# A change to a kernel

A Trainium2 kernel in raw Bass. Each change is traced through the code before it is run; then its result is given, and at the end why.

## The inputs

From the reference program:

~~~python
D_MODEL = 1024
BATCH = 1
SEQ = 512
DEPTH = 2
CHUNK = 64
Q_BLOCK = 128
ROPE_THETA = 10000.0
NORM_EPS = 1e-6
A_HEADS = 4
A_QK_DIM = 64
A_V_DIM = 2 * A_QK_DIM
B_HEADS = 8
B_Q_RANK = 256
B_KV_RANK = 128
B_NOPE_DIM = 64
B_ROPE_DIM = 32
B_V_DIM = 64
C_HEADS = 16
C_HEAD_DIM = 64
C_WIDTH = C_HEADS * C_HEAD_DIM
A_Q_COLS = A_HEADS * 2 * A_QK_DIM
A_V_COLS = A_HEADS * A_V_DIM
AB_IN_SPLITS = (A_Q_COLS, A_Q_COLS, A_V_COLS, B_Q_RANK, B_KV_RANK, B_ROPE_DIM)
AB_IN_DIM = sum(AB_IN_SPLITS)
AB_OUT_DIM = A_HEADS * A_V_DIM + B_HEADS * B_V_DIM
D_FF = ((8 * D_MODEL // 3 + 255) // 256) * 256
N_EVEN = (DEPTH + 1) // 2
N_ODD = DEPTH // 2
kernel_name = "hybrid_diff_mla_stickbreak_trunk"
_drawn_inputs = setup_inputs
def setup_inputs(seed: int = 0) -> dict:
    key = jax.random.key(seed)
    keys = list(jax.random.split(key, 32))
    def dense(shape, fan_in):
        return jax.random.normal(keys.pop(), shape, jnp.float32) * fan_in ** -0.5
    def gain(shape):
        return 1.0 + 0.02 * jax.random.normal(keys.pop(), shape, jnp.float32)
    return {
        "x": jax.random.normal(keys.pop(), (BATCH, SEQ, D_MODEL), jnp.float32),
        "norm_mix": gain((DEPTH, D_MODEL)),
        "norm_ffn": gain((DEPTH, D_MODEL)),
        "ab_w_in": dense((N_EVEN, D_MODEL, AB_IN_DIM), D_MODEL),
        "a_q_norm": gain((N_EVEN, A_QK_DIM)),
        "a_k_norm": gain((N_EVEN, A_QK_DIM)),
        "a_lambda": 0.1 * jax.random.normal(keys.pop(), (N_EVEN, 4, A_QK_DIM), jnp.float32),
        "a_out_norm": gain((N_EVEN, A_V_DIM)),
        "b_q_a_norm": gain((N_EVEN, B_Q_RANK)),
        "b_w_q_b": dense((N_EVEN, B_Q_RANK, B_HEADS * (B_NOPE_DIM + B_ROPE_DIM)), B_Q_RANK),
        "b_kv_a_norm": gain((N_EVEN, B_KV_RANK)),
        "b_w_kv_b": dense((N_EVEN, B_KV_RANK, B_HEADS * (B_NOPE_DIM + B_V_DIM)), B_KV_RANK),
        "b_q_nope_norm": gain((N_EVEN, B_NOPE_DIM)),
        "b_q_rope_norm": gain((N_EVEN, B_ROPE_DIM)),
        "b_k_nope_norm": gain((N_EVEN, B_NOPE_DIM)),
        "b_k_rope_norm": gain((N_EVEN, B_ROPE_DIM)),
        "ab_w_out": dense((N_EVEN, AB_OUT_DIM, D_MODEL), AB_OUT_DIM),
        "c_w_in": dense((N_ODD, D_MODEL, 3 * C_WIDTH), D_MODEL),
        "c_w_out": dense((N_ODD, C_WIDTH, D_MODEL), C_WIDTH),
        "ffn_w_gate": dense((DEPTH, D_MODEL, D_FF), D_MODEL),
        "ffn_w_up": dense((DEPTH, D_MODEL, D_FF), D_MODEL),
        "ffn_w_down": dense((DEPTH, D_FF, D_MODEL), D_FF),
    }
def setup_inputs(seed=0):
    import zlib
    import numpy as np
    out = dict(_drawn_inputs(seed))
    spreads = {}
    factors = {'norm_ffn': 3.15,
     'a_q_norm': 4.466,
     'a_k_norm': 5.018,
     'a_out_norm': 4.832,
     'b_q_a_norm': 8.0,
     'b_kv_a_norm': 8.0,
     'b_q_nope_norm': 8.0,
     'b_q_rope_norm': 8.0,
     'b_k_nope_norm': 8.0,
     'b_k_rope_norm': 8.0}
    for name, (base, spread) in spreads.items():
        noise = np.random.default_rng([zlib.crc32(name.encode()), seed]).standard_normal(out[name].shape)
        drawn = base * np.exp(spread * noise) if base else spread * noise
        out[name] = jnp.asarray(drawn.astype(out[name].dtype))
    for name, factor in factors.items():
        out[name] = (out[name] * factor).astype(out[name].dtype)
    return out
~~~

## The kernel

This version passes the check below. Parts that the changes do not touch are left out, as marked.

~~~python
import math
import numpy as np
import concourse.bass as bass
from concourse import mybir
F32 = mybir.dt.float32
F32R = mybir.dt.float32r
ALU = mybir.AluOpType
ACT = mybir.ActivationFunctionType
AX = mybir.AxisListType.X
P = 128
D = 1024
SEQ = 512
KT = D // P
NB = SEQ // P
CHUNK = 64
EPS = 1e-6
THETA = 10000.0
BIG = -1e30
A_HEADS, A_DIM = 4, 64
B_HEADS, B_NOPE, B_ROPE, B_V = 8, 64, 32, 64
B_QK = B_NOPE + B_ROPE
# ... lines 22 to 27 left out
WSLOTS = 3
W_IN = KT * P
W_DOWN = HALF_F * P
# ... lines 31 to 43 left out
TQ = [min(b * P, SEQ - 256) for b in range(NB)]
TW = [SEQ - q for q in TQ]
TO = [sum(TW[:b]) for b in range(NB)]
TWS = sum(TW)
MATS = ["ident", "ones"]
# ... lines 49 to 51 left out
T_M = 0
# ... lines 53 to 69 left out
T_L0 = 484
# ... lines 71 to 78 left out
Z_B = (Z_B0, Z_B1)
# ... lines 80 to 89 left out
def trunk(nc, xt, w_ab, w_in, w_down, mats, masks_a, masks_c, tabs, rows, vecs, out):
    cursor = [nc.sbuf_base]
    def place(name, shape, dt, at=None):
        size = 4 * int(np.prod(shape[1:]))
        off = cursor[0] if at is None else at
        off = (off + 31) // 32 * 32
        t = nc.alloc_sbuf_tensor_at(name, list(shape), dt, offset=off)
        if at is None:
            cursor[0] = off + size
        return t, off + size
    def pair(name, shape, at=None):
        a, end = place(name + "_hi", shape, F32R, at)
        b, end = place(name + "_lo", shape, F32R, None if at is None else end)
        return (a, b), end
    x, _ = place("x", [P, KT, SEQ], F32)
    wraw, _ = place("wraw", [P, WSLOTS, W_DOWN], F32)
# ... lines 106 to 112 stand in the diff
    r0 = cursor[0]
    rstd, _ = place("rstd", [P, SEQ], F32)
    r0 = (r0 + 31) // 32 * 32
    h0 = cursor[0]
    (hhi, hlo), _ = pair("h", [P, KT, SEQ])
    phase0 = cursor[0]
    (mhi, mlo), _ = pair("mixed", [P, KT, SEQ])
# ... lines 120 to 132 stand in the diff
    tbk, _ = place("tbk", [P, NB, 2 * B_ROPE], F32)
    t2, _ = place("t2", [P, 2 * NB * 2 * A_DIM], F32)
    assert cursor[0] <= nc.sbuf_usable_end, cursor[0]
    half = 4 * KT * SEQ
    q0 = phase0 + 2 * half
    assert vb0 == phase0 + 2 * half + 4 * B_HEADS * NB * (B_QK + B_NOPE)
    latn, end = place("latn", [P, NB, LAT], F32, at=phase0 + half // 2)
    assert end <= phase0 + half - 4 * 2 * NB * B_ROPE
    t2b, _ = place("t2b", [P, 2 * NB * B_ROPE], F32, at=phase0 + half - 4 * 2 * NB * B_ROPE)
    lat_sq, end = place("lat_sq", [P, NB, LAT], F32, at=phase0 + half)
    bk_sq, end = place("bk_sq", [P, 2, 4 * B_NOPE], F32, at=phase0 + half + half // 2)
    pj_sq, end = place("pj_sq", [P, SEQ], F32, at=phase0 + 2 * half - 4 * SEQ)
# ... lines 145 to 151 stand in the diff
    assert end <= bq0
    krs, end = place("krs", [P, NB, B_ROPE], F32, at=r0)
    krpad, end = place("krpad", [P, NB, B_QK], F32, at=end)
    assert end <= r0 + 4 * SEQ
    qa, _ = place("qa", [P, 2, NB, 4 * A_DIM], F32, at=phase0)
    ka, _ = place("ka", [P, 2, NB, 4 * A_DIM], F32, at=phase0 + half)
    vsize = 4 * NB * 2 * P
# ... lines 159 to 167 stand in the diff
    sqn, end = place("sqn", [P, 4, SEQ], F32, at=vb0)
    ssum, _ = place("ssum", [P, SEQ], F32, at=end)
    zeros = ptlo
    f_of = (pair("f0", [P, HALF_F, SEQ], at=phase0)[0], pair("f1", [P, HALF_F, SEQ], at=phase0)[0])
    end = phase0 + 2 * 4 * HALF_F * SEQ
    fy, end = place("fy", [P, SEQ], F32, at=end)
    fs, end = place("fs", [P, SEQ], F32, at=end)
    fu, end = place("fu", [P, SEQ], F32, at=end)
    fa, end = place("fa", [P, SEQ], F32, at=end)
    assert end <= vb0
    c0 = phase0 + 2 * 4 * KT * SEQ
    (cqhi, cqlo), end = pair("cq", [P, 2, SEQ], at=c0)
    ck, end = place("ck", [P, 2, SEQ], F32R, at=end)
    cv, end = place("cv", [P, NB, 2, P], F32R, at=end)
    cyq, end = place("cyq", [P, SEQ], F32, at=end)
    cyk, end = place("cyk", [P, SEQ], F32, at=end)
    cyv, end = place("cyv", [P, SEQ], F32, at=end)
    cmats, end = place("cmats", [P, 2, P], F32R, at=end)
    csmask, end = place("csmask", [P, 2, 256], F32R, at=end)
    (cz0, cz0lo), end = pair("cs0", [P, TWS], at=end)
    (cz1, cz1lo), end = pair("cs1", [P, TWS], at=end)
    cshi, cslo = (cz0, cz1), (cz0lo, cz1lo)
    ca0, end = place("ca0", [P, TWS], F32, at=end)
    ca1, end = place("ca1", [P, TWS], F32, at=end)
    ca = (ca0, ca1)
    cs, end = place("cs", [P, TWS], F32, at=end)
    co, _ = place("co", [P, SEQ], F32, at=end)
    assert end + 4 * SEQ <= nc.sbuf_usable_end, end
    crawm, end = place("crawm", [P, 768], F32, at=end - 4 * TWS)
    bank = [nc.alloc_psum_tensor(f"bank{i}", [P, SEQ], F32) for i in range(8)]
    sems = {}
    def S(name):
        if name not in sems:
            sems[name] = nc.alloc_semaphore(name)
        return sems[name]
    def wait(eng, name, value):
        if not isinstance(value, int) or value > 0:
            eng.wait_ge(S(name), value)
    M = {n: mat[:, i, :] for i, n in enumerate(MATS)}
    def v(col, n=1, rows=P):
        return vec[0:rows, col:col + n]
    def tile_at(t, k, rows=slice(0, P)):
# ... lines 210 to 220 left out
    def load_chunk(sp, g, s, src, width):
        wait(sp, "w_lo", g - (WSLOTS - 1))
        sp.dma_start(wraw[:, s, 0:width], src).then_inc(S(f"w_in{s}"), 16)
    def split_hi(act, g, s, use, width=W_IN):
        act.wait_ge(S(f"w_in{s}"), 16 * use)
        wait(act, "chunk_done", g - (WSLOTS - 1))
        nc.scalar.activation(whi[:, s, 0:width], wraw[:, s, 0:width], ACT.Copy).then_inc(S("w_hi"), 1)
# ... lines 228 to 232 left out
    def split_lo(pool, g, s, width):
        pool.wait_ge(S("w_hi"), g + 1)
        nc.gpsimd.tensor_tensor(wlo[:, s, 0:width], wraw[:, s, 0:width], whi[:, s, 0:width],
                                ALU.subtract).then_inc(S("w_lo"), 1)
# ... lines 237 to 276 left out
    def rs_sum_pe(sources, cols, nh, b):
        for i in range(NB):
            for n, (src, rows) in enumerate(sources):
                last = nc.tensor.matmul(bank[b][:, i * nh:(i + 1) * nh], src[0:rows, i * P:(i + 1) * P],
                                        cols[0:rows, :], start=(n == 0), stop=(n == len(sources) - 1))
        last.then_inc(S("rs_sum"), 1)
# ... lines 283 to 317 left out
    def rs_spread_pe(pe, name, b):
        pe.wait_ge(S("rs_root"), ROOT[name] + 1)
        for i in range(NB):
            z = tiny[:, Z_O + i:Z_O + i + 1]
            last = nc.tensor.matmul(bank[b][:, i * P:(i + 1) * P], z.broadcast_to([P, P]), M["ident"], start=True,
                                    stop=True)
        last.then_inc(S("rs_spread"), 1)
# ... lines 325 to 515 left out
    OUT, TRQ, TRK = 5, 3, 4
# ... lines 517 to 520 left out
    def col(t, n=1):
        return tiny[:, t:t + n]
# ... lines 523 to 600 left out
    def lat_lo_dve(dve, k):
        dve.wait_ge(S("l_hi"), k + 1)
        hi, lo = lat_parts(k)
        nc.vector.scalar_tensor_tensor(lo, bank[LAT_BANK[k]][:], v(LAT_V[k]), hi, ALU.mult,
                                       ALU.subtract).then_inc(S("l_lo"), 1)
    def rope_kr_dve(dve):
# ... lines 607 to 616 left out
        nc.vector.tensor_tensor(o, krs[:], tbk[:, :, 0:B_ROPE], ALU.mult).then_inc(S("kr_c"), 1)
        dve.wait_ge(S("kr_c"), 3)
        nc.vector.tensor_tensor(o, o, t, ALU.add).then_inc(S("kr"), 1)
# ... lines 620 to 625 left out
    def kr_hi_act(act):
        act.wait_ge(S("kr_t"), 1)
        r = slice(B_NOPE, B_QK)
        nc.scalar.activation(bkhi[r, :], bank[LAT_BANK[0]][r, :], ACT.Copy).then_inc(S("kr_hi"), 1)
    def kr_lo_dve(dve):
        dve.wait_ge(S("kr_hi"), 1)
        r = slice(B_NOPE, B_QK)
        nc.vector.tensor_tensor(bklo[r, :], bank[LAT_BANK[0]][r, :], bkhi[r, :], ALU.subtract).then_inc(S("kr_lo"), 1)
    KV_BANK = (2, 3, 5)
# ... lines 635 to 639 left out
    def bq_pe(pe, hf, i):
# ... lines 641 to 652 left out
        last.then_inc(S("bq" if i < NB - 1 else "chunk_done"), 1)
    def bkv_pe(pe, hf, i):
# ... lines 655 to 658 left out
        if n >= 3:
            pe.wait_ge(S("bv_lo"), n - 2)
        o, c = bank[KV_BANK[n % 3]][:, 0:BKV_N], slice(i * P, (i + 1) * P)
# ... lines 662 to 665 left out
    def bq_act(act, hf, i):
        n = NB * hf + i
# ... lines 668 to 674 stand in the diff
            act.wait_ge(S("bq_sum"), n - 1)
        nc.scalar.activation(bq_sq[:, i % 2, :], bank[i % 2][:, 0:BQ_N], ACT.Square).then_inc(S("bq_sq"), 1)
    def bq_dve(dve, hf, i):
        dve.wait_ge(S("bq_sq"), NB * hf + i + 1)
        y = bq_sq[:, i % 2, :].rearrange("p (h n) -> p h n", h=4)
        nc.vector.reduce_sum(tiny[:, T_BS + 48 * hf + i:T_BS + 48 * hf + 16:NB], y[:, :, 0:B_NOPE], AX)
        nc.vector.reduce_sum(tiny[:, T_BS + 48 * hf + 32 + i:T_BS + 48 * hf + 48:NB], y[:, :, B_NOPE:B_QK], AX).then_inc(S("bq_sum"), 1)
# ... lines 682 to 689 stand in the diff
    def bkv_dve(dve, hf, i):
        n = NB * hf + i
        b = bank[KV_BANK[n % 3]]
# ... lines 693 to 700 stand in the diff
        dve.wait_ge(S("bq_sum"), NB * hf + NB)
        dve.wait_ge(S("bk_sum"), NB * hf + NB)
        dve.wait_ge(S("rs_root"), ROOT[f"b{hf}"])
        nc.vector.scalar_tensor_tensor(col(T_M, 32), col(T_BS + 48 * hf, 32), 1.0 / B_NOPE, spread(col(T_EPS), [P, 32]),
                                       ALU.mult, ALU.add)
        nc.vector.scalar_tensor_tensor(col(T_M + 32, 16), col(T_BS + 48 * hf + 32, 16), 1.0 / B_ROPE,
                                       spread(col(T_EPS), [P, 16]), ALU.mult, ALU.add).then_inc(S("rs_mean"), 1)
    def b_pair_pool(pool, pr):
        hf, h, z = pr // 2, 2 * pr, Z_B[pr // 2] + 8 * (pr % 2)
        pool.wait_ge(S("rs_root"), ROOT[f"b{hf}"] + 1)
        pool.wait_ge(S("bq_ev"), NB * hf + NB)
        pool.wait_ge(S("bk_ev"), NB * hf + NB)
        wait(pool, "b_rope", 4 * pr)
# ... lines 714 to 722 left out
        nc.gpsimd.tensor_tensor(t[:, :, :, 0:s], q[:, :, :, c + s:B_QK], tab(B_ROPE, s), ALU.mult).then_inc(S("b_rope"), 1)
# ... lines 724 to 726 left out
        nc.gpsimd.tensor_tensor(q[:, :, :, c:B_QK], q[:, :, :, c:B_QK], tab(0, B_ROPE), ALU.mult).then_inc(S("b_rope"), 1)
        pool.wait_ge(S("b_rope"), 4 * pr + 3)
        nc.gpsimd.tensor_tensor(q[:, :, :, c:B_QK], q[:, :, :, c:B_QK], t, ALU.add).then_inc(S("b_rope"), 1)
        pool.wait_ge(S("b_rope"), 4 * pr + 4)
        nc.gpsimd.tensor_tensor(flat(qb, c, B_QK), flat(qb, c, B_QK), root(32, B_ROPE), ALU.mult).then_inc(S("b_qk"), 1)
# ... lines 732 to 740 left out
    def pj_pe(pe, p, c, i):
# ... lines 742 to 750 left out
        for k in range(4):
# ... lines 752 to 754 left out
            nc.tensor.matmul(o, tok(hlo, 4 * c + k, i), whi[:, slot(g), w], start=False, stop=False,
                             skip_group_check=True)
# ... lines 757 to 762 left out
    def qk_act(act, p, t):
        n = 2 * p + t
        act.wait_ge(*at_pj(p, t))
        wait(act, "pj_sum", n)
# ... lines 767 to 769 left out
    def qk_dve(dve, p, t):
# ... lines 771 to 777 left out
        if t == 0:
            dve.wait_ge(S("tabs"), 4)
            wait(dve, "pj_add", p)
# ... lines 781 to 783 left out
        nc.vector.tensor_tensor(o, y, of(0, A_DIM), ALU.mult).then_inc(S("pj_c"), 1)
        nc.vector.reduce_sum(col(t_as(p) + 8 * t, 8), pj_sq[:].rearrange("p (j n) -> p j n", n=A_DIM),
                             AX).then_inc(S("pj_sum"), 1)
    def qk_add_pool(pool, p):
        pool.wait_ge(S("pj_c"), 2 * p + 2)
        dst, _ = qk_of(p)
        o = dst[:, p % 2, :, :].rearrange("p i n -> p (i n)")
        nc.gpsimd.tensor_tensor(o, o, t2[:], ALU.add).then_inc(S("pj_add"), 1)
    def k_scale_pool(pool, p):
        pool.wait_ge(S("pj_add"), p + 1)
# ... lines 794 to 796 left out
        nc.gpsimd.tensor_tensor(o, o, spread(z, [P, 16, A_DIM]), ALU.mult).then_inc(S("pj_k"), 1)
    def qk_mean_dve(dve, p):
# ... lines 799 to 802 left out
        nc.vector.scalar_tensor_tensor(col(T_M, 16).rearrange("p (i j) -> p i j", i=NB),
                                       col(t_as(p), 16).rearrange("p (i j) -> p i j", i=NB), 1.0 / n, e, ALU.mult,
                                       ALU.add).then_inc(S("rs_mean"), 1)
# ... lines 806 to 810 left out
    def va_dve(dve, p, t):
        dve.wait_ge(S("va_hi"), NB * (p - 4) + 2 * t + 2)
        for i in (2 * t, 2 * t + 1):
            nc.vector.scalar_tensor_tensor(valo[p - 4][:, i, :], pj_of(i), col(Z_LAT + 3 * NB + i),
                                           vahi[p - 4][:, i, :], ALU.mult, ALU.subtract).then_inc(S("va_lo"), 1)
    PO = (0, 256, 512, 896)
    PT_AT = ((0, 0, SEQ), (SEQ, P, SEQ), (SEQ + 384 + P, P, SEQ))
    V_AT = (0, SEQ, SEQ + 384 + 256, SEQ + 384)
# ... lines 819 to 827 left out
        at, lo, hi = PT_AT[c]
# ... lines 829 to 831 left out
    def b_scores_pe(pe, u):
        pe.wait_ge(S("h_qlo"), u + 1)
# ... lines 834 to 848 stand in the diff
    def b_max_dve(dve, u, c):
# ... lines 850 to 861 left out
    def b_probs_act(act, u, c):
        b, n = B_MAX[c]
        act.wait_ge(S("h_r"), 3 * u + c + 1)
        for j in range(b, b + n):
            nc.scalar.activation(p_of(pn, j), p_of(pn, j), ACT.Copy, scale=col(T_R + j)).then_inc(S("h_p"), 1)
# ... lines 867 to 869 left out
    def b_pt_act(act, u, c):
        act.wait_ge(S("h_t"), 3 * u + c + 1)
        hi, src = pt_parts(pthi, c)
        nc.scalar.activation(hi, src, ACT.Copy).then_inc(S("h_phi"), 1)
    def b_pt_dve(dve, u, c):
        dve.wait_ge(S("h_phi"), 3 * u + c + 1)
        hi, src = pt_parts(pthi, c)
        nc.vector.tensor_tensor(pt_parts(ptlo, c)[0], src, hi, ALU.subtract).then_inc(S("h_plo"), 1)
# ... lines 878 to 898 stand in the diff
        pe.wait_ge(S("b_nope"), 2 * (u // 2) + 2)
        if u:
            pe.wait_ge(S("h_qlo"), u)
        else:
            pe.wait_ge(S("bv_lo"), 2 * NB)
        for i in range(NB):
            last = nc.tensor.transpose(bank[TRQ][0:B_QK, i * P:(i + 1) * P], qb[:, u, i, :], M["ident"])
        last.then_inc(S("h_qt"), 1)
        if u:
            pe.wait_ge(S("h_klo"), u)
# ... lines 909 to 913 left out
    def b_qk_act(act, u):
        act.wait_ge(S("h_qt"), u + 1)
        nc.scalar.activation(bqhi[0:B_QK, :], bank[TRQ][0:B_QK, :], ACT.Copy,
                             scale=tiny[0:B_QK, T_BQ:T_BQ + 1]).then_inc(S("h_qhi"), 1)
        act.wait_ge(S("h_kt"), u + 1)
        nc.scalar.activation(bkhi[0:B_NOPE, :], bank[TRK][0:B_NOPE, :], ACT.Copy,
                             scale=v(V_BK, rows=B_NOPE)).then_inc(S("h_khi"), 1)
    def b_qk_dve(dve, u):
        dve.wait_ge(S("h_qhi"), u + 1)
        nc.vector.scalar_tensor_tensor(bqlo[0:B_QK, :], bank[TRQ][0:B_QK, :], tiny[0:B_QK, T_BQ:T_BQ + 1], bqhi[0:B_QK, :],
                                       ALU.mult, ALU.subtract).then_inc(S("h_qlo"), 1)
        dve.wait_ge(S("h_khi"), u + 1)
        nc.vector.scalar_tensor_tensor(bklo[0:B_NOPE, :], bank[TRK][0:B_NOPE, :], v(V_BK, rows=B_NOPE),
                                       bkhi[0:B_NOPE, :], ALU.mult, ALU.subtract).then_inc(S("h_klo"), 1)
    OF_B = dict(s=3, mx=0, nm=3, e=NB, r=3, p=NB, t=3, phi=3, plo=3)
    def at_a(what, value):
        return S("h_" + what), value + B_HEADS * OF_B.get(what, 1)
# ... lines 931 to 942 stand in the diff
        if b == 2 and u == 0:
# ... lines 944 to 957 stand in the diff
        return col(Z_Q + 16 * (u // 2) + 4 * b + 2 * (u % 2) + j, n)
    def a_max_dve(dve, u, b):
        if b < 2:
            dve.wait_ge(*at_a("s", 5 * u + b + 1))
            nc.vector.reduce_max(col(T_MX + 2 * b, 2), bank[b][:].rearrange("p (j n) -> p j n", j=2),
                                 AX).then_inc(S("h_mx"), 1)
        else:
            for j in range(2):
                dve.wait_ge(*at_a("s", 5 * u + 3 + (j + 1 if b == 3 else 0)))
                last = nc.vector.reduce_max(col(T_MX + 2 * b + j), a_score_of(b, j), AX)
            last.then_inc(S("h_mx"), 1)
        dve.wait_ge(*at_a("mx", NB * u + b + 1))
# ... lines 970 to 973 left out
    def a_exp_act(act, u, b):
        act.wait_ge(*at_a("nm", NB * u + b + 1))
# ... lines 976 to 978 left out
    def a_probs_dve(dve, u, c):
        b, n = B_MAX[c]
        l = col(T_L + 2 * b, 2 * n).rearrange("p (b j) -> p b j", j=2)
        dve.wait_ge(*at_a("e", 8 * u + 2 * (b + n)))
        nc.vector.reciprocal(col(T_R + b, n), l[:, :, 1]).then_inc(S("h_r"), 1)
        dve.wait_ge(*at_a("r", 3 * u + c + 1))
# ... lines 985 to 987 left out
        for k in range(b, b + n):
            nc.vector.scalar_tensor_tensor(p_of(pn, k), p_of(e1, k), col(T_RHO + k), p_of(pn, k), ALU.mult,
                                           ALU.add).then_inc(S("h_p"), 1)
        if c == 2:
            l0 = tiny[:, T_L:T_L + 8:2]
            nc.vector.scalar_tensor_tensor(col(T_L0, NB), l0, EPS, l0, ALU.mult, ALU.mult).then_inc(S("a_l0"), 1)
    def a_ptrans_pe(pe, u):
        pe.wait_ge(*at_a("p", NB * u + NB))
        pt_trans_pe(pe)
    def a_pt_act(act, u, c):
        act.wait_ge(*at_a("t", 3 * u + c + 1))
        hi, src = pt_parts(pthi, c)
        nc.scalar.activation(hi, src, ACT.Copy).then_inc(S("h_phi"), 1)
    def a_pt_dve(dve, u, c):
        dve.wait_ge(*at_a("phi", 3 * u + c + 1))
        hi, src = pt_parts(pthi, c)
        nc.vector.tensor_tensor(pt_parts(ptlo, c)[0], src, hi, ALU.subtract).then_inc(S("h_plo"), 1)
    def a_values_pe(pe, u, kb):
# ... lines 1006 to 1012 stand in the diff
        c = slice(P * (u % 2), P * (u % 2) + P)
        for n, (a, t) in enumerate(((hi, pthi), (hi, ptlo), (lo, pthi))):
            last = nc.tensor.matmul(bank[OUT][:, TQ[kb]:SEQ], a[:, kb, c], t[:, V_AT[kb]:V_AT[kb] + TW[kb]],
                                    start=(kb == 0 and n == 0), stop=(kb == NB - 1 and n == 2))
# ... lines 1017 to 1034 stand in the diff
    def a_qk_act(act, u):
# ... lines 1036 to 1056 stand in the diff
        if u:
            act.wait_ge(*at_a("mlo", u))
        nc.scalar.activation(on[:], bank[OUT][:], ACT.Copy, scale=col(T_OG)).then_inc(S("a_og"), 1)
# ... lines 1060 to 1084 stand in the diff
    def out_step_pe(g, e, b, k, first, start, stop):
        w = slice((4 * e + k) * P, (4 * e + k + 1) * P)
        nc.tensor.matmul(b, whi[:, slot(g), w], mhi[:, first + k, :], start=start, stop=False)
        nc.tensor.matmul(b, whi[:, slot(g), w], mlo[:, first + k, :], start=False, stop=False)
        return nc.tensor.matmul(b, wlo[:, slot(g), w], mhi[:, first + k, :], start=False, stop=stop)
    def ob_pe(pe, u, e):
        g = G_OB + u
        pe.wait_ge(S("w_lo"), g + 1)
        if u == 0 and e == 0:
            pe.wait_ge(S("h_mlo"), B_HEADS)
            pe.wait_ge(S("va_lo"), 2 * NB)
        else:
            pe.wait_ge(S("ob_x"), 2 * u + e)
        for k in range(4):
            last = out_step_pe(g, e, bank[7][:], k, A_HEADS, k == 0, k == 3)
        last.then_inc(S("chunk_done" if e else "ob"), 1)
    def ob_dve(dve, u, e):
# ... lines 1102 to 1106 left out
        nc.vector.tensor_tensor(x[:, d, :], bank[7][:], x[:, d, :], ALU.add).then_inc(S("ob_x"), 1)
    OA_BANK = (6, 7, 2, OUT)
    def oa_pe(pe, d, tiles):
        g, e, b = G_OA + d // 2, d % 2, bank[OA_BANK[d % 4]][:]
        if tiles[0] == 0:
# ... lines 1112 to 1114 left out
            elif d == 0:
                pe.wait_ge(*at_a("mlo", A_HEADS - 1))
            elif d == 1:
                pe.wait_ge(S("ob_x"), KT)
            elif d == 3:
                pe.wait_ge(S("a_og"), A_HEADS)
        if tiles[-1] == A_HEADS - 1:
            pe.wait_ge(*at_a("mlo", A_HEADS))
# ... lines 1123 to 1126 left out
    def oa_dve(dve, d):
# ... lines 1128 to 1131 left out
        nc.vector.tensor_tensor(x[:, d, :], bank[OA_BANK[d % 4]][:], x[:, d, :], ALU.add).then_inc(S("out_x"), 1)
# ... lines 1133 to 1161 left out
        for kb in range(NB):
# ... lines 1163 to 1192 left out
        for kb in range(NB):
# ... lines 1194 to 1221 left out
        for kb in range(NB):
# ... lines 1223 to 1269 left out
    def c_v_act(act, u):
        act.wait_ge(S("c_vt"), u + 1)
        src, hi, _ = c_v_parts()
# ... lines 1273 to 1277 left out
    with nc.Block() as block:
        @block.sync
        def _(sp):
# ... lines 1281 to 1290 left out
            sp.dma_start(rawm[:], masks_a[:, :, :]).then_inc(S("masks_in"), 16)
# ... lines 1292 to 1327 left out
        def _(pool):
# ... lines 1329 to 1363 left out
            for u in range(B_HEADS):
# ... lines 1365 to 1375 left out
                elif u in (2, 4):
                    qk_add_pool(pool, 1 + u // 2)
# ... lines 1378 to 1383 stand in the diff
                norm_pool(pool, 1, d)
                if d % 2:
# ... lines 1386 to 1404 left out
        def _(act):
# ... lines 1406 to 1450 left out
            for u in range(B_HEADS):
                if u in (2, 4):
                    qk_act(act, 1 + u // 2, 1)
# ... lines 1454 to 1460 stand in the diff
                b_exp_act(act, u, 3)
                for c in range(3):
# ... lines 1463 to 1465 left out
                if u < B_HEADS - 1:
                    b_qk_act(act, u + 1)
                else:
# ... lines 1469 to 1474 stand in the diff
                if u in (1, 3):
# ... lines 1476 to 1488 stand in the diff
                a_exp_act(act, u, 2)
                a_exp_act(act, u, 3)
                if u:
                    a_mhi_act(act, u - 1)
                hi_static(act, 22 + u)
                if u < A_HEADS - 1:
# ... lines 1495 to 1500 stand in the diff
            a_mhi_act(act, A_HEADS - 1)
            for d in range(KT):
# ... lines 1503 to 1545 left out
            def c_lower_act(u, j):
                act.wait_ge(S("c_o"), u * 2 + (j + 1))
                nc.scalar.activation(co[C_DIM * j:C_DIM * (j + 1), :], bank[CO][C_DIM:P, :],
                                     ACT.Copy).then_inc(S("c_lower"), 1)
            def cout_act(u, j):
                act.wait_ge(S("c_out"), u * 2 + (j + 1))
                r = slice(C_DIM * j, C_DIM * (j + 1))
                nc.scalar.activation(tile_at(mhi, u, r), as3(co[r, :], u), ACT.Copy).then_inc(S("c_mhi"), 1)
# ... lines 1554 to 1560 left out
            ffn_act(act, 1, None)
        @block.vector
# ... lines 1563 to 1568 stand in the diff
                                    ALU.mult).then_inc(S("lam_prod"), 1)
            nc.vector.tensor_scalar(tiny[:, T_OG:T_OG + 1], v(V_AO), 1.0 - LAM0, None,
# ... lines 1571 to 1583 left out
            nc.vector.tensor_tensor(tiny[:, T_LD:T_LD + 1], tiny[:, T_LE + 1:T_LE + 2], tiny[:, T_LE:T_LE + 1],
                                    ALU.subtract).then_inc(S("lam"), 1)
            dve.wait_ge(S("lam"), 1)
            nc.vector.tensor_scalar(tiny[:, T_NLAM:T_NLAM + 1], tiny[:, T_LD:T_LD + 1], -LAM0, None,
# ... lines 1588 to 1594 stand in the diff
            lat_lo_dve(dve, 2)
            for t in range(2):
# ... lines 1597 to 1610 left out
            nc.vector.memset(pthi[:, SEQ + 384:SEQ + 384 + P].bitcast(F32), 0.0)
            nc.vector.memset(ptlo[:, SEQ + 384:SEQ + 384 + P].bitcast(F32), 0.0)
            b_qk_dve(dve, 0)
            for t in range(2):
                qk_dve(dve, 1, t)
# ... lines 1616 to 1628 stand in the diff
                if u == 6:
                    va_dve(dve, 4, 1)
                for c in range(1, 3):
                    b_inv_dve(dve, u, c)
                if u < B_HEADS - 1:
                    b_qk_dve(dve, u + 1)
                else:
# ... lines 1636 to 1641 stand in the diff
                    qk_dve(dve, 2 + u // 2, 0)
                if u in (5, 7):
                    va_dve(dve, 2 + u // 2, 0)
# ... lines 1645 to 1652 stand in the diff
                    va_dve(dve, 5, 1)
# ... lines 1654 to 1658 left out
                a_probs_dve(dve, u, 1)
# ... lines 1660 to 1667 stand in the diff
                for c in range(3):
                    a_pt_dve(dve, u, c)
                ob_dve(dve, u, 1)
            u = A_HEADS - 1
# ... lines 1672 to 1684 left out
            def c_out(u, j):
                dve.wait_ge(S("c_lower"), u * 2 + (j + 1))
                r = slice(C_DIM * j, C_DIM * (j + 1))
                nc.vector.tensor_tensor(co[r, :], bank[CO][0:C_DIM, :], co[r, :], ALU.add).then_inc(S("c_out"), 1)
            def c_out_lo(u, j):
                dve.wait_ge(S("c_mhi"), u * 2 + (j + 1))
                r = slice(C_DIM * j, C_DIM * (j + 1))
                nc.vector.tensor_tensor(tile_at(mlo, u, r), as3(co[r, :], u), tile_at(mhi, u, r),
                                        ALU.subtract).then_inc(S("c_mlo"), 1)
# ... lines 1694 to 1742 left out
        def _(pe):
# ... lines 1744 to 1746 left out
            pe.wait_ge(S("zeros"), 1)
# ... lines 1748 to 1751 left out
            nc.tensor.matmul(bank[5][:, 0:2], M["ones"], tiny[:, T_LP:T_LP + 2], start=True,
                             stop=True).then_inc(S("lam_sum"), 1)
# ... lines 1754 to 1776 left out
            for u in range(B_HEADS):
# ... lines 1778 to 1787 left out
                pj_pe(pe, p, c, 3)
# ... lines 1789 to 1803 stand in the diff
                ob_pe(pe, u, 1)
                for kb in range(NB):
                    a_values_pe(pe, u, kb)
            u = A_HEADS - 1
# ... lines 1808 to 1860 left out
def constants():
# ... lines 1862 to 1870 stand in the diff
    masks_c[:, P:2 * P] = -1.0
    masks_c[:, 256:384] = later
    masks_c[:, 512:640] = BIG
    masks_c[:, 640:768] = later
    def table(half):
        freq = np.power(f(THETA), -np.arange(half, dtype=f) / f(half)).astype(f)
        ang = (np.arange(SEQ, dtype=f)[:, None] * freq[None, :]).astype(f)
# ... lines 1878 to 1882 left out
def layout(i):
# ... lines 1884 to 1899 left out
    for hf in range(2):
# ... lines 1901 to 1909 left out
    rows = []
# ... lines 1911 to 1913 left out
        rows.append(np.stack([gate, up], axis=1).reshape(-1, P, W_IN))
# ... lines 1915 to 1952 left out
~~~

## The check

Each version is built for the chip and then run in the instruction-level simulator with its race detector on. The run must end, and the outputs must be finite and agree with the reference within bounds. A version can fail by a data race, a semaphore race, a deadlock, NaN or inf, wrong values, a read of memory that it has not written, or a refusal by the build. The simulator fills memory that was never written with NaN and refuses most reads of bytes that still belong to an earlier tile.

## Change 1, to the kernel above

~~~diff
--- before.py
+++ after.py
@@ -106,7 +106,7 @@
     (whi, wlo), _ = pair("w", [P, WSLOTS, W_DOWN])
     mat, _ = place("mat", [P, len(MATS), P], F32)
     ident_r, _ = place("ident_r", [P, P], F32R)
-    cmask, _ = place("cmask", [P, 2, 256], F32R)
+    bo, _ = place("bo", [P, SEQ], F32)
     vec, _ = place("vec", [P, V_N], F32)
     tiny, _ = place("tiny", [P, T_N], F32)
     cursor[0] += 128
@@ -120,13 +120,14 @@
     qb, _ = place("qb", [P, B_HEADS, NB, B_QK], F32)
     kb, _ = place("kb", [P, B_HEADS, NB, B_NOPE], F32)
     vb0 = cursor[0]
-    (vbhi, vblo), _ = pair("vb", [P, NB, B_HEADS * B_V])
+    vb, _ = place("vb", [P, NB, B_HEADS, 2 * B_V], F32R)
     pt0 = cursor[0]
     (pthi, ptlo), _ = pair("pt", [P, TWS])
     pn, _ = place("pn", [P, TWS], F32)
     bq0 = cursor[0]
-    (bqhi, bqlo), _ = pair("bq", [P, SEQ])
-    (bkhi, bklo), _ = pair("bk", [P, SEQ])
+    aq2, _ = place("aq2", [P, 2, SEQ], F32R)
+    ak2, _ = place("ak2", [P, 2, SEQ], F32R)
+    bqhi, bqlo, bkhi, bklo = aq2[:, 0, :], aq2[:, 1, :], ak2[:, 0, :], ak2[:, 1, :]
     tq, _ = place("tq", [P, NB, 2 * A_DIM], F32)
     tk, _ = place("tk", [P, NB, 2 * A_DIM], F32)
     tbq, _ = place("tbq", [P, NB, 2 * B_ROPE], F32)
@@ -145,7 +146,7 @@
     bq_sq, end = place("bq_sq", [P, 2, 4 * B_QK], F32, at=phase0 + half // 2)
     rawt, end = place("rawt", [P, NB * 2 * (A_DIM + B_ROPE)], F32, at=q0)
     rawg, end = place("rawg", [P, 4 * (A_DIM + B_ROPE)], F32, at=end)
-    rawm, end = place("rawm", [P, 2, 256], F32, at=end)
+    rawm, end = place("rawm", [P, 2, SEQ], F32, at=end)
     assert end <= q0 + 4 * B_HEADS * NB * B_QK
     (qlhi, qllo), end = pair("ql", [P, 2, SEQ], at=pt0)
     (kvhi, kvlo), end = pair("kvl", [P, SEQ], at=end)
@@ -159,9 +160,10 @@
     kb0 = q0 + 4 * B_HEADS * NB * B_QK
     vahi = [place(f"va{n}_hi", [P, NB, 2 * P], F32R, at=at)[0] for n, at in enumerate((q0, q0 + vsize))]
     valo = [place(f"va{n}_lo", [P, NB, 2 * P], F32R, at=at)[0] for n, at in enumerate((kb0, q0 + 2 * vsize))]
-    (akhi, aklo), end = pair("ak", [P, SEQ], at=bq0)
-    (aqhi, aqlo), end = pair("aq", [P, 2, SEQ], at=end)
-    assert end <= bq0 + 4 * (4 * SEQ + 4 * NB * A_DIM + 4 * NB * B_ROPE)
+    aq1, end = place("aq1", [P, 2, SEQ], F32R, at=bq0 + 4 * 4 * SEQ)
+    ak1, end = place("ak1", [P, 2, SEQ], F32R, at=end)
+    assert end <= cursor[0]
+    M0 = B_QK
     e1, end = place("e1", [P, TWS], F32, at=h0)
     on, end = place("on", [P, SEQ], F32, at=end)
     osq, end = place("osq", [P, SEQ], F32, at=end)
@@ -668,7 +670,7 @@
         act.wait_ge(*at_bq(hf, i))
         if n == 0:
             act.wait_ge(S("tabs"), 4)
-            act.wait_ge(S("cmask"), 1)
+            act.wait_ge(S("cmask"), 4)
         y = bank[i % 2][:, 0:BQ_N].rearrange("p (h n) -> p h n", h=4)
         nc.scalar.activation(qb[:, 4 * hf:4 * hf + 4, i, :], y, ACT.Copy).then_inc(S("bq_ev"), 1)
         if n >= 2:
@@ -682,8 +684,8 @@
     def bkv_act(act, hf, i):
         n = NB * hf + i
         act.wait_ge(*at_bkv(hf, i))
-        c = slice(256 * hf, 256 * hf + 256)
-        nc.scalar.activation(vbhi[:, i, c], bank[KV_BANK[n % 3]][:, 256:512], ACT.Copy)
+        nc.scalar.activation(vb[:, i, 4 * hf:4 * hf + 4, 0:B_V],
+                             bank[KV_BANK[n % 3]][:, 256:512].rearrange("p (h n) -> p h n", h=4), ACT.Copy)
         if n >= 2:
             act.wait_ge(S("bk_sum"), n - 1)
         nc.scalar.activation(bk_sq[:, i % 2, :], bank[KV_BANK[n % 3]][:, 0:256], ACT.Square).then_inc(S("bk_sq"), 1)
@@ -693,8 +695,9 @@
         dve.wait_ge(S("bk_sq"), n + 1)
         nc.vector.tensor_copy(kb[:, 4 * hf:4 * hf + 4, i, :],
                               b[:, 0:256].rearrange("p (h n) -> p h n", h=4)).then_inc(S("bk_ev"), 1)
-        c = slice(256 * hf, 256 * hf + 256)
-        nc.vector.tensor_tensor(vblo[:, i, c], b[:, 256:512], vbhi[:, i, c], ALU.subtract).then_inc(S("bv_lo"), 1)
+        heads = slice(4 * hf, 4 * hf + 4)
+        nc.vector.tensor_tensor(vb[:, i, heads, B_V:2 * B_V], b[:, 256:512].rearrange("p (h n) -> p h n", h=4),
+                                vb[:, i, heads, 0:B_V], ALU.subtract).then_inc(S("bv_lo"), 1)
         nc.vector.reduce_sum(tiny[:, T_BS + 48 * hf + 16 + i:T_BS + 48 * hf + 32:NB], bk_sq[:, i % 2, :].rearrange("p (h n) -> p h n", h=4),
                              AX).then_inc(S("bk_sum"), 1)
     def b_mean_dve(dve, hf):
@@ -834,15 +837,14 @@
         pe.wait_ge(S("h_klo"), u + 1)
         if u == 0:
             pe.wait_ge(S("kr_lo"), 1)
+            pe.wait_ge(S("cmask"), 4)
         else:
             pe.wait_ge(S("h_plo"), 3 * u)
         for b in range(NB):
             o, w = b_score_of(b), SW[b]
             for n, (a, c) in enumerate(((bqhi, bkhi), (bqhi, bklo), (bqlo, bkhi))):
-                nc.tensor.matmul(o, a[0:B_QK, b * P:(b + 1) * P], c[0:B_QK, 0:w], start=(n == 0), stop=False,
-                                 skip_group_check=True)
-            last = nc.tensor.matmul(o[:, w - 256:w], ident_r[:], cmask[:, 0 if b == 0 else 1, :], start=False,
-                                    stop=True, skip_group_check=True)
+                last = nc.tensor.matmul(o, a[:, b * P:(b + 1) * P], c[:, 0:w], start=(n == 0), stop=(n == 2),
+                                        skip_group_check=True)
             if b:
                 last.then_inc(S("h_s"), 1)
     B_MAX = ((0, 2), (2, 1), (3, 1))
@@ -878,21 +880,31 @@
     def b_values_pe(pe, u, kb):
         pe.wait_ge(S("h_plo"), 3 * u + min(kb + 1, 3))
         if kb == 0:
-            wait(pe, "h_mlo", u)
-        c = slice(P * (u // 2), P * (u // 2) + P)
-        for n, (a, t) in enumerate(((vbhi, pthi), (vbhi, ptlo), (vblo, pthi))):
-            last = nc.tensor.matmul(bank[OUT][:, TQ[kb]:SEQ], a[:, kb, c], t[:, V_AT[kb]:V_AT[kb] + TW[kb]],
-                                    start=(kb == 0 and n == 0), stop=(kb == NB - 1 and n == 2))
+            wait(pe, "b_add", u)
+        for n, (rows, t) in enumerate(((P, pthi), (B_V, ptlo))):
+            last = nc.tensor.matmul(bank[OUT][0:rows, TQ[kb]:SEQ], vb[:, kb, u, 0:rows],
+                                    t[:, V_AT[kb]:V_AT[kb] + TW[kb]], start=(kb == 0 and n == 0),
+                                    stop=(kb == NB - 1), skip_group_check=True)
         if kb == NB - 1:
             last.then_inc(S("h_o"), 1)
-    def b_out_act(act, u):
+    def b_rows(u):
+        return slice(64 * (u % 2), 64 * (u % 2) + 64)
+    def b_lower_act(act, u):
         act.wait_ge(S("h_o"), u + 1)
-        r = slice(64 * (u % 2), 64 * (u % 2) + 64)
-        nc.scalar.activation(mhi[r, A_HEADS + u // 2, :], bank[OUT][r, :], ACT.Copy).then_inc(S("h_mhi"), 1)
-    def b_out_dve(dve, u):
+        wait(act, "h_mlo", u - 1)
+        nc.scalar.activation(bo[b_rows(u), :], bank[OUT][B_V:P, :], ACT.Copy).then_inc(S("b_lower"), 1)
+    def b_add_dve(dve, u):
+        dve.wait_ge(S("b_lower"), u + 1)
+        r = b_rows(u)
+        nc.vector.tensor_tensor(bo[r, :], bank[OUT][0:B_V, :], bo[r, :], ALU.add).then_inc(S("b_add"), 1)
+    def b_mhi_act(act, u):
+        act.wait_ge(S("b_add"), u + 1)
+        r = b_rows(u)
+        nc.scalar.activation(mhi[r, A_HEADS + u // 2, :], bo[r, :], ACT.Copy).then_inc(S("h_mhi"), 1)
+    def b_mlo_dve(dve, u):
         dve.wait_ge(S("h_mhi"), u + 1)
-        r = slice(64 * (u % 2), 64 * (u % 2) + 64)
-        nc.vector.tensor_tensor(mlo[r, A_HEADS + u // 2, :], bank[OUT][r, :], mhi[r, A_HEADS + u // 2, :],
+        r = b_rows(u)
+        nc.vector.tensor_tensor(mlo[r, A_HEADS + u // 2, :], bo[r, :], mhi[r, A_HEADS + u // 2, :],
                                 ALU.subtract).then_inc(S("h_mlo"), 1)
     def b_qk_pe(pe, u):
         pe.wait_ge(S("b_qk"), u // 2 + 1)
@@ -931,12 +943,14 @@
     def a_score_of(b, j):
         if b < 2:
             return bank[b][:, 256 * j:256 * j + 256]
-        return bank[(2, 6)[j]][:, 0:384] if b == 2 else bank[j][:]
+        return bank[(2, 6)[j]][:, 0:384] if b == 2 else bank[(TRQ, TRK)[j]][:]
     def a_scores_pe(pe, u, b):
         if b == 0:
             pe.wait_ge(*at_a("qlo", 2 * u + 2))
-            pe.wait_ge(*at_a("klo", u + 1))
+            pe.wait_ge(*at_a("klo", 2 * u + 2))
+            pe.wait_ge(S("a_dup"), 2 * u + 2)
             if u == 0:
+                pe.wait_ge(S("a_rows"), 4)
                 pe.wait_ge(S("h_plo"), 3 * B_HEADS)
             else:
                 pe.wait_ge(*at_a("plo", 3 * u))
@@ -944,14 +958,10 @@
             pe.wait_ge(S("va_lo"), NB + 2)
         w = SW[b]
         for j in range(2):
-            if b == 3:
-                pe.wait_ge(*at_a("e", 8 * u + 2 * j + 2))
             o = a_score_of(b, j)
-            for n, (a, c) in enumerate(((aqhi, akhi), (aqhi, aklo), (aqlo, akhi))):
-                nc.tensor.matmul(o, a[:, j, b * P:(b + 1) * P], c[:, 0:w], start=(n == 0), stop=False,
-                                 skip_group_check=True)
-            last = nc.tensor.matmul(o[:, w - 256:w], ident_r[:], cmask[:, 0 if b == 0 else 1, :], start=False,
-                                    stop=True, skip_group_check=True)
+            for n, (a, c) in enumerate(((aq1, ak1), (aq2, ak2))):
+                last = nc.tensor.matmul(o, a[:, j, b * P:(b + 1) * P], c[:, j, 0:w], start=(n == 0), stop=(n == 1),
+                                        skip_group_check=True)
             if j or b == 3:
                 last.then_inc(S("h_s"), 1)
     def zq(u, b, j=0, n=1):
@@ -1006,7 +1016,7 @@
         pe.wait_ge(*at_a("plo", 3 * u + min(kb + 1, 3)))
         if kb == 0:
             if u == 0:
-                pe.wait_ge(S("h_mlo"), B_HEADS)
+                pe.wait_ge(S("b_add"), B_HEADS)
             else:
                 pe.wait_ge(S("a_og"), u)
         hi, lo = vahi[u // 2], valo[u // 2]
@@ -1017,18 +1027,18 @@
         if kb == NB - 1:
             last.then_inc(S("h_o"), 1)
     def a_qk_pe(pe, u):
-        pe.wait_ge(S("pj_add"), u // 2 + 1)
+        pe.wait_ge(S("pj_add"), 4)
         if u == 0:
             pe.wait_ge(S("h_qlo"), B_HEADS)
             pe.wait_ge(S("h_klo"), B_HEADS)
         else:
-            pe.wait_ge(*at_a("qlo", 2 * u))
-            pe.wait_ge(*at_a("klo", u))
-            wait(pe, "a_on", u - 1)
+            pe.wait_ge(*at_a("e", 8 * u - 1))
         for i in range(NB):
             last = nc.tensor.transpose(bank[TRQ][:, i * P:(i + 1) * P], qa[:, u // 2, i, P * (u % 2):P * (u % 2) + P], M["ident"])
         last.then_inc(S("h_qt"), 1)
         pe.wait_ge(S("pj_k"), u // 2 + 1)
+        if u:
+            pe.wait_ge(*at_a("e", 8 * u))
         for i in range(NB):
             last = nc.tensor.transpose(bank[TRK][:, i * P:(i + 1) * P], ka[:, u // 2, i, P * (u % 2):P * (u % 2) + P], M["ident"])
         last.then_inc(S("h_kt"), 1)
@@ -1036,21 +1046,33 @@
         act.wait_ge(*at_a("qt", u + 1))
         for j in range(2):
             r = slice(64 * j, 64 * j + 64)
-            nc.scalar.activation(aqhi[r, j, :], bank[TRQ][r, :], ACT.Copy).then_inc(S("h_qhi"), 1)
+            nc.scalar.activation(aq1[0:A_DIM, j, :], bank[TRQ][r, :], ACT.Copy).then_inc(S("h_qhi"), 1)
         act.wait_ge(*at_a("kt", u + 1))
-        nc.scalar.activation(akhi[:], bank[TRK][:], ACT.Copy).then_inc(S("h_khi"), 1)
+        for j in range(2):
+            r = slice(64 * j, 64 * j + 64)
+            nc.scalar.activation(ak1[0:A_DIM, j, :], bank[TRK][r, :], ACT.Copy).then_inc(S("h_khi"), 1)
+    def a_dup_act(act, u):
+        act.wait_ge(*at_a("qhi", 2 * u + 2))
+        nc.scalar.activation(aq2[0:A_DIM, :, :], aq1[0:A_DIM, :, :], ACT.Copy).then_inc(S("a_dup"), 1)
+        act.wait_ge(*at_a("khi", 2 * u + 2))
+        nc.scalar.activation(ak1[A_DIM:P, :, :], ak1[0:A_DIM, :, :], ACT.Copy).then_inc(S("a_dup"), 1)
     def a_qk_dve(dve, u):
         for j in range(2):
             dve.wait_ge(*at_a("qhi", 2 * u + j + 1))
             r = slice(64 * j, 64 * j + 64)
-            nc.vector.tensor_tensor(aqlo[r, j, :], bank[TRQ][r, :], aqhi[r, j, :], ALU.subtract).then_inc(S("h_qlo"), 1)
-        dve.wait_ge(*at_a("khi", u + 1))
-        nc.vector.tensor_tensor(aklo[:], bank[TRK][:], akhi[:], ALU.subtract).then_inc(S("h_klo"), 1)
-    def a_zero_dve(dve):
+            nc.vector.tensor_tensor(aq1[A_DIM:P, j, :], bank[TRQ][r, :], aq1[0:A_DIM, j, :],
+                                    ALU.subtract).then_inc(S("h_qlo"), 1)
+        for j in range(2):
+            dve.wait_ge(*at_a("khi", 2 * u + j + 1))
+            r = slice(64 * j, 64 * j + 64)
+            nc.vector.tensor_tensor(ak2[0:A_DIM, j, :], bank[TRK][r, :], ak1[0:A_DIM, j, :],
+                                    ALU.subtract).then_inc(S("h_klo"), 1)
+    def a_rows_dve(dve):
         dve.wait_ge(S("h_s"), 3 * B_HEADS)
-        for t in (aqhi, aqlo):
-            nc.vector.memset(t[64:128, 0, :].bitcast(F32), 0.0)
-            nc.vector.memset(t[0:64, 1, :].bitcast(F32), 0.0)
+        for t in (aq2, ak2):
+            nc.vector.memset(t[A_DIM:M0, :, :].bitcast(F32), 0.0).then_inc(S("a_rows"), 1)
+            nc.vector.tensor_copy(t[M0:P, 1, :], t[M0:P, 0, :]).then_inc(S("a_rows"), 1)
+    O_SUM, O_SPREAD = 0, 1
     def a_osq_act(act, u):
         act.wait_ge(*at_a("o", u + 1))
         nc.scalar.activation(osq[:], bank[OUT][:], ACT.Square).then_inc(S("a_osq"), 1)
@@ -1060,25 +1082,28 @@
     def a_osum_pe(pe, u):
         pe.wait_ge(S("a_osq"), u + 1)
         if u < A_HEADS - 1:
-            pe.wait_ge(*at_a("klo", u + 2))
-        rs_sum_pe([(osq, P)], M["ones"][:, 0:1], 1, TRK)
+            pe.wait_ge(*at_a("e", 8 * u + 10))
+        rs_sum_pe([(osq, P)], M["ones"][:, 0:1], 1, O_SUM)
     def a_omean_dve(dve, u):
         dve.wait_ge(S("rs_sum"), SUM[f"o{u}"] + 1)
         dve.wait_ge(S("a_l0"), u + 1)
         dve.wait_ge(S("rs_root"), ROOT[f"o{u}"])
-        nc.vector.scalar_tensor_tensor(col(T_M, NB), bank[TRK][:, 0:NB], 1.0 / (2 * A_DIM), col(T_L0, NB), ALU.mult,
+        nc.vector.scalar_tensor_tensor(col(T_M, NB), bank[O_SUM][:, 0:NB], 1.0 / (2 * A_DIM), col(T_L0, NB), ALU.mult,
                                        ALU.add).then_inc(S("rs_mean"), 1)
     def a_ospread_pe(pe, u):
         if u < A_HEADS - 1:
-            pe.wait_ge(*at_a("qlo", 2 * u + 4))
-        rs_spread_pe(pe, f"o{u}", TRQ)
+            pe.wait_ge(*at_a("e", 8 * u + 12))
+        rs_spread_pe(pe, f"o{u}", O_SPREAD)
     def a_on_dve(dve, u):
         dve.wait_ge(S("rs_spread"), SPREAD[f"o{u}"] + 1)
         dve.wait_ge(S("a_og"), u + 1)
-        nc.vector.tensor_tensor(on[:], on[:], bank[TRQ][:], ALU.mult).then_inc(S("a_on"), 1)
+        nc.vector.tensor_tensor(on[:], on[:], bank[O_SPREAD][:], ALU.mult).then_inc(S("a_on"), 1)
     def a_mhi_act(act, u):
         act.wait_ge(S("a_on"), u + 1)
         nc.scalar.activation(mhi[:, u, :], on[:], ACT.Copy).then_inc(S("h_mhi"), 1)
+    def a_mlo_pool(pool, u):
+        pool.wait_ge(*at_a("mhi", u + 1))
+        nc.gpsimd.tensor_tensor(mlo[:, u, :], on[:], mhi[:, u, :], ALU.subtract).then_inc(S("h_mlo"), 1)
     def a_mlo_dve(dve, u):
         dve.wait_ge(*at_a("mhi", u + 1))
         nc.vector.tensor_tensor(mlo[:, u, :], on[:], mhi[:, u, :], ALU.subtract).then_inc(S("h_mlo"), 1)
@@ -1378,6 +1403,8 @@
                 elif u in (3, 5):
                     k_scale_pool(pool, (u + 1) // 2)
             for u in range(A_HEADS):
+                if u:
+                    a_mlo_pool(pool, u - 1)
                 lo(22 + u)
             lo(26)
             for d in range(KT):
@@ -1454,7 +1481,7 @@
                 if u == 6:
                     va_act(act, 4, 1)
                 if u:
-                    b_out_act(act, u - 1)
+                    b_lower_act(act, u - 1)
                 b_exp_act(act, u, 0)
                 b_exp_act(act, u, 1)
                 b_exp_act(act, u, 2)
@@ -1469,6 +1496,10 @@
                     a_qk_act(act, 0)
                 for c in range(3):
                     b_pt_act(act, u, c)
+                if u:
+                    b_mhi_act(act, u - 1)
+                if u == B_HEADS - 1:
+                    a_dup_act(act, 0)
                 hi_static(act, 14 + u)
                 if u == 6:
                     rs_act(act, "q1", 16)
@@ -1476,13 +1507,15 @@
                     qk_act(act, 2 + u // 2, 0)
                 if u in (5, 7):
                     va_act(act, 2 + u // 2, 0)
-            b_out_act(act, B_HEADS - 1)
+            b_lower_act(act, B_HEADS - 1)
             for u in range(A_HEADS):
                 if u:
                     a_osq_act(act, u - 1)
                 a_exp_act(act, u, 0)
                 if u:
                     rs_act(act, f"o{u - 1}", NB)
+                if u == 0:
+                    b_mhi_act(act, B_HEADS - 1)
                 a_exp_act(act, u, 1)
                 if u == 0:
                     va_act(act, 5, 1)
@@ -1495,6 +1528,8 @@
                     a_qk_act(act, u + 1)
                 for c in range(3):
                     a_pt_act(act, u, c)
+                if u < A_HEADS - 1:
+                    a_dup_act(act, u + 1)
             hi_static(act, 26)
             a_osq_act(act, A_HEADS - 1)
             rs_act(act, f"o{A_HEADS - 1}", NB)
@@ -1563,6 +1598,8 @@
         def _(dve):
             nc.vector.memset(zeros[:, 0:SEQ].bitcast(F32), 0.0).then_inc(S("zeros"), 1)
             nc.vector.memset(col(T_EPS), EPS)
+            nc.vector.memset(bqlo[M0:P, :].bitcast(F32), 0.0).then_inc(S("cmask"), 1)
+            nc.vector.memset(bklo[M0:P, :].bitcast(F32), 0.0).then_inc(S("cmask"), 1)
             dve.wait_ge(S("vec_in"), 16)
             nc.vector.tensor_tensor(tiny[:, T_LP:T_LP + 1], v(V_LAM), v(V_LAM + 1), ALU.mult).then_inc(S("lam_prod"), 1)
             nc.vector.tensor_tensor(tiny[:, T_LP + 1:T_LP + 2], v(V_LAM + 2), v(V_LAM + 3),
@@ -1588,7 +1625,8 @@
                                     ALU.add).then_inc(S("lam"), 1)
             dve.wait_ge(S("lam"), 2)
             dve.wait_ge(S("masks_in"), 16)
-            nc.vector.tensor_copy(cmask[:], rawm[:]).then_inc(S("cmask"), 1)
+            nc.vector.tensor_copy(bqhi[M0:P, :], rawm[M0:P, 0, :]).then_inc(S("cmask"), 1)
+            nc.vector.tensor_copy(bkhi[M0:P, :], rawm[M0:P, 1, :]).then_inc(S("cmask"), 1)
             lat_lo_dve(dve, 0)
             lat_lo_dve(dve, 1)
             rope_kr_dve(dve)
@@ -1616,13 +1654,13 @@
             for u in range(B_HEADS):
                 b_max_dve(dve, u, 0)
                 if u:
-                    b_out_dve(dve, u - 1)
+                    b_add_dve(dve, u - 1)
                 b_max_dve(dve, u, 1)
                 b_max_dve(dve, u, 2)
                 if u in (1, 3, 5):
                     qk_mean_dve(dve, {1: 0, 3: 2, 5: 3}[u])
                 if u == B_HEADS - 1:
-                    a_zero_dve(dve)
+                    a_rows_dve(dve)
                 b_inv_dve(dve, u, 0)
                 if u in (2, 4):
                     qk_dve(dve, 1 + u // 2, 1)
@@ -1636,6 +1674,8 @@
                     a_qk_dve(dve, 0)
                 for c in range(3):
                     b_pt_dve(dve, u, c)
+                if u:
+                    b_mlo_dve(dve, u - 1)
                 if u == 6:
                     qk_mean_dve(dve, 1)
                 if u in (1, 3):
@@ -1645,8 +1685,10 @@
             for u in range(A_HEADS):
                 a_max_dve(dve, u, 0)
                 if u == 0:
-                    b_out_dve(dve, B_HEADS - 1)
+                    b_add_dve(dve, B_HEADS - 1)
                 a_max_dve(dve, u, 1)
+                if u == 0:
+                    b_mlo_dve(dve, B_HEADS - 1)
                 if u:
                     a_omean_dve(dve, u - 1)
                 if u == 0:
@@ -1660,8 +1702,6 @@
                 if u:
                     a_on_dve(dve, u - 1)
                 a_probs_dve(dve, u, 2)
-                if u:
-                    a_mlo_dve(dve, u - 1)
                 ob_dve(dve, u, 0)
                 if u < A_HEADS - 1:
                     a_qk_dve(dve, u + 1)
@@ -1789,15 +1829,13 @@
                 for kb in range(NB):
                     b_values_pe(pe, u, kb)
             for u in range(A_HEADS):
-                a_scores_pe(pe, u, 0)
-                a_scores_pe(pe, u, 1)
+                for b in range(NB):
+                    a_scores_pe(pe, u, b)
                 if u:
                     a_osum_pe(pe, u - 1)
-                a_scores_pe(pe, u, 2)
-                a_scores_pe(pe, u, 3)
+                ob_pe(pe, u, 0)
                 if u:
                     a_ospread_pe(pe, u - 1)
-                ob_pe(pe, u, 0)
                 if u < A_HEADS - 1:
                     a_qk_pe(pe, u + 1)
                 a_ptrans_pe(pe, u)
@@ -1862,9 +1900,11 @@
     f = np.float32
     i = np.arange(P)
     mats = np.stack([np.eye(P, dtype=f), np.ones((P, P), f)], axis=1)
-    hidden = np.where(i[:, None] // CHUNK < i[None, :] // CHUNK, f(BIG), f(0))
-    masks_a = np.zeros((P, 2, 256), f)
-    masks_a[:, 0, :P], masks_a[:, 0, P:], masks_a[:, 1, P:] = hidden, BIG, hidden
+    masks_a = np.zeros((P, 2, SEQ), f)
+    chunk = np.arange(SEQ) // CHUNK
+    for c in range(SEQ // CHUNK):
+        masks_a[B_QK + c, 0] = chunk == c
+        masks_a[B_QK + c, 1] = np.where(chunk > c, f(BIG), f(0))
     later = np.where(i[None, :] <= i[:, None], f(BIG), f(0))
     masks_c = np.zeros((P, 768), f)
     masks_c[:, 0:P] = -(i[:, None] >= i[None, :]).astype(f)
~~~

### Trace

1. The hunks, in order.
- `cmask` (2 x 256 words) becomes `bo` (512 words).
- `vbhi`/`vblo` become one `vb`. The bq/bk pairs become the halves of `aq2` and `ak2`.
- `rawm` doubles to 4096 bytes.
- `aq1` and `ak1` are placed at `bq0 + 8192`, over tq, tk, tbq, tbk and part of t2.
- The `cmask` waits go from 1 to 4. V writers use the interleaved `vb`.
- B scores contract all 128 rows, with the mask in rows 96..127. B values use two matmuls per block.
- `b_out_*` splits into lower, add, mhi and mlo, with semaphores `b_lower` and `b_add`.
- A scores use two matmuls, and b=3 moves to banks 3 and 4. O sum and spread move to banks 0 and 1.
- A's q/k writers change; `a_dup_act`, `a_rows_dve` and `a_mlo_pool` are new.
- Queue orders change on all compute engines. `masks_a` becomes an indicator and a BIG table.

2. Space. `bo` is 2048 bytes like `cmask`. `vb` is 4·8·128·4 = 16384, equal to the old pair. `aq2` and `ak2` take 8192, equal to the four old tiles. `rawm` ends at q0 + 3072 + 1536 + 4096 = q0 + 8704, below the asserted q0 + 12288. `aq1`/`ak1` end at bq0 + 16384; the placed area ends at bq0 + 8192 + 2048 + 2048 + 1024 + 1024 + 4096 = bq0 + 18432. Nothing grows.

3. Does the B mask arithmetic hold? Row 96+c of `bqhi` is 1 where the query chunk is c; row 96+c of `bkhi` is BIG where the key chunk exceeds c. hi·hi gives BIG exactly for later chunks. `bqlo` and `bklo` are memset to 0 in 96..127, so the cross products add 0. Rows 104..127 come from `np.zeros`, so no unwritten row is contracted. Rows 0:96 of q, 0:64 of k and 64:96 (`kr_hi`, `kr_lo`) have writers and waits. `pe.wait_ge(S("cmask"), 4)` covers all four fills. Closed.

4. Can `rawm` be overwritten by `qb` before its copies? The first `qb` writer waits for `cmask` 4. Two of the increments are the early memsets, so 4 needs both copies. Closed by that value.

5. A score arithmetic. `aq1` = [qhi; qlo] and `ak1` = [khi; khi] give qhi·khi + qlo·khi. `aq2` = [qhi; 0; indicator] and `ak2` = [klo; 0; BIG rows] give qhi·klo plus the mask. j=1 gets its rows through `t[M0:P, 1, :]` copied from j=0. The three products and the mask are complete. PE waits for qlo 2u+2, klo 2u+2, `a_dup` 2u+2 and `a_rows` 4 (two tiles, two increments each).

6. Do writes into `aq2`/`ak2` meet B's last readers? `a_rows_dve` waits for `h_s` 24 = 3·8, and each head increments on b=1,2,3, after b=0 in PE order. The Trainium skill's tensor engine page states that matmuls complete in program order. `a_dup_act(0)` waits for qhi, which follows transposes issued behind `b_scores_pe(7)`. The same chain protects `ak2[0:64]`. For u+1 the transposes stand behind scores(u).

7. Do `aq1`/`ak1` overwrite live tables? tq, tk and t2 are last read by `qk_dve` and `qk_add_pool`; `a_qk_pe` now waits for `pj_add` 4, all four p. tbq's readers run in `b_pair_pool`, whose `b_rope` increments are waited for before `b_qk`; `b_qk_pe(7)` waits for `b_qk` 4, and `a_qk_pe(0)` for `h_qlo` 8. Closed.

8. Offsets. B gives qhi, khi, qlo and klo 8 increments each, so the default offset of 8 stands. A gives two per head for all four; waits at 2u+j+1 and 2u+2 agree.

9. B values. n=0 writes 128 rows over columns 0..511 at kb=0 with start, setting the bits. The 64-row `ptlo` matmul then accumulates. Rows 0:64 hold vhi·(phi+plo), rows 64:128 vlo·phi; `b_add_dve` sums them. For odd u the operands are PSUM 0:64 and SBUF `bo[64:128]`, only one SBUF tensor input, so the vector page's two-SBUF-input hang condition does not apply. PE reuses OUT after `b_add` u, and the add itself follows `b_lower`. For `bo`, `b_lower_act(u)` waits for `h_mlo` u-1, meaning head u-2, the last user of that half, is finished. At u=7 that is 6, heads 0..5.

10. Does the B order deadlock? Iteration 1: ACT b_lower(0) needs `h_o` 1; DVE adds after max 0; PE values(1) need `b_add` 1. mhi(0) follows the three ACT pt splits, and mlo(0) the three DVE ones. In A iteration 0, b_lower(7), exp 0, mhi(7) on ACT meet max 0, add(7), max 1, mlo(7) on DVE. PE has already issued all scores before `ob_pe(0,0)` waits for `h_mlo` 8. No cycle.

11. Banks in A. Scores b=3 write 3 and 4 after qlo/klo 2u+2, hence after ACT and DVE read the transposes. `a_qk_pe(u+1)` waits for e 8u+7 on bank 3, then 8u+8 on bank 4. The body of `a_exp_act` is partly left out; the removed wait `8u + 2j + 2` and `8 * u + 2 * (b + n)` give two increments per b, one per j being the natural reading. Sum(u-1) takes bank 0 after e 8u+2, spread(u-1) bank 1 after 8u+4. The transposes of `a_ptrans_pe(u)` overwrite them after p 4u+4, whose last increment is from `a_probs_dve(u, 2)`, which DVE issues after omean(u-1) and on(u-1); the skill's tensor page gives DVE a strict FIFO.

12. A order, u=1: PE scores 0..3, sum(0), ob(1,0), spread(0), qk(2). ACT osq(0), exp 0, root, exp 1..3, mhi(0). DVE max 0, max 1, omean(0), later on(0). Sum needs only exp 0; spread needs exp 1, after the root, after omean. Removing the b=3 wait on e lets all scores precede sum. ob(1,0) needs `ob_x` 2 from iteration 0. It runs through.

13. `a_mlo_pool(u-1)` waits for mhi 8+u. Its delay of `lo(22+u)` is bounded by ACT's mhi(u-1), itself ahead of `hi_static(22+u)`, so that split was already waiting there. `h_mlo` now has DVE and Pool as sources. Can Pool's first satisfy a wait for 8? Pool's needs on(0), which needs spread(0), behind `ob_pe(0,0)` on PE, which has met 8 already. The last head's `a_mlo_dve` call lies in omitted lines; its `on` write waits for mlo 11, so the later increment is ordered too. `on` is rewritten only after mlo u.

14. Do mhi/mlo heads 0,1 overwrite `qa`/`ka` pair 0? They are written in iterations 1 and 2; `a_qk_pe(1)` read pair 0 in iteration 0. Closed.

15. Weighing. No fault is found. The riskiest new access is the b=3 score write to banks 3 and 4 beside their use for transposes; `pe.wait_ge(*at_a("klo", 2 * u + 2))` and the e waits in `a_qk_pe` close it. Residual doubt lies in omitted lines, such as the increments of `a_exp_act` and any other `cmask` wait. The forecast is a pass.

Verdict before the run: it passes the check (chance of passing: 83 in 100).

### Result

The version passed the check. It also gave the right result on a Trainium2 chip.

## Why change 1 passed

A near version read memory that it had not written, or went out of bounds:

~~~text
RuntimeError: Attempt to read data for sbuf tensor aq2_99 (id: 56) accessed memory that's potentially conflicting with
  - bq_hi_69 (line 96, 
~~~

From that version to this one:

~~~diff
--- before.py
+++ after.py
@@ -126,6 +126,7 @@
     pn, _ = place("pn", [P, TWS], F32)
     bq0 = cursor[0]
-    (bqhi, bqlo), _ = pair("bq", [P, SEQ])
-    (bkhi, bklo), _ = pair("bk", [P, SEQ])
+    aq2, _ = place("aq2", [P, 2, SEQ], F32R)
+    ak2, _ = place("ak2", [P, 2, SEQ], F32R)
+    bqhi, bqlo, bkhi, bklo = aq2[:, 0, :], aq2[:, 1, :], ak2[:, 0, :], ak2[:, 1, :]
     tq, _ = place("tq", [P, NB, 2 * A_DIM], F32)
     tk, _ = place("tk", [P, NB, 2 * A_DIM], F32)
@@ -160,7 +161,5 @@
     vahi = [place(f"va{n}_hi", [P, NB, 2 * P], F32R, at=at)[0] for n, at in enumerate((q0, q0 + vsize))]
     valo = [place(f"va{n}_lo", [P, NB, 2 * P], F32R, at=at)[0] for n, at in enumerate((kb0, q0 + 2 * vsize))]
-    aq2, end = place("aq2", [P, 2, SEQ], F32R, at=bq0)
-    ak2, end = place("ak2", [P, 2, SEQ], F32R, at=end)
-    aq1, end = place("aq1", [P, 2, SEQ], F32R, at=end)
+    aq1, end = place("aq1", [P, 2, SEQ], F32R, at=bq0 + 4 * 4 * SEQ)
     ak1, end = place("ak1", [P, 2, SEQ], F32R, at=end)
     assert end <= cursor[0]
~~~

The easiest place to break is the mask rows 96..127 of `aq2` and `ak2`. B fills them once, through `bqhi[M0:P, :]`, `bkhi[M0:P, :]` and the two memsets. A never fills these rows of slot 0 again. `a_rows_dve` reads them with `nc.vector.tensor_copy(t[M0:P, 1, :], t[M0:P, 0, :])`, and the second score matmul of `a_scores_pe` contracts all 128 rows. What makes this legal is `bqhi, bqlo, bkhi, bklo = aq2[:, 0, :], aq2[:, 1, :], ak2[:, 0, :], ak2[:, 1, :]`: writer and reader use one tensor.

The near version placed `bq` and `bk` as pairs and put a second tensor `aq2` at `bq0`. The first half of `aq2` had the same addresses as `bq_hi`, but its mask rows had been written only under `bq_hi`. The message names exactly that: a read of `aq2` conflicting with `bq_hi`. The reading instruction is not printed; likely it is the copy in `a_rows_dve`, the first printed read. The deciding rule, that the simulator refuses most reads of bytes still owned by an earlier tensor when they are read under another name, comes from the check's text and the message. The near version on a chip: not run. In this version PE waits for `cmask` 4 before B's first scores and for `a_rows` 4 before A's.

The trace in hindsight. The forecast was right. Steps 3 and 5 came nearest to the decisive point: they follow the mask rows from their four fills to both slots. Neither asks under which name the source rows were written; step 1 alone records that the pairs became halves of `aq2` and `ak2`. Step 15 picks banks 3 and 4 as the riskiest access, not the shared name. Recounting the bytes, the semaphore targets and the orders: one loose sentence is "Nothing grows" in step 2, which holds for the placed area as a whole but not for `rawm`, which doubles inside its asserted bound; Step 11 rests on the left-out increments of `a_exp_act`, step 13 on a left-out call of `a_mlo_dve`. Step 7 does not follow the readers of `tbk`, which `aq1`/`ak1` also overwrite, and step 14 covers heads 0 and 1 only. The simulator pass settles for the checker the doubt about the exp increments.

To carry over. When a change reuses rows that an earlier phase filled, check that the later read goes through the same tensor as the fill, not a second tensor placed at the same offset.
